# A change to a kernel

A Trainium2 kernel in Tile. Each change is traced through the code before it is run; then its result is given, and at the end why.

## The inputs

From the reference program:

~~~python
D_MODEL = 1024
BATCH = 1
SEQ = 1024
DEPTH = 1
HEAD_DIM = 64
SSM_WIDTH = 3 * D_MODEL // 8
FFT_WIDTH = D_MODEL // 4
ATT_WIDTH = D_MODEL - SSM_WIDTH - FFT_WIDTH
SSM_GROUP = 16
SSM_GROUPS = SSM_WIDTH // SSM_GROUP
SSM_STATE = 64
FFT_HEADS = FFT_WIDTH // HEAD_DIM
N_Q_HEADS = ATT_WIDTH // HEAD_DIM
N_KV_HEADS = 2
GQA_GROUP = N_Q_HEADS // N_KV_HEADS
KV_WIDTH = N_KV_HEADS * HEAD_DIM
IN_WIDTH = SSM_WIDTH + FFT_WIDTH + ATT_WIDTH + 2 * KV_WIDTH
WINDOW = 128
BLOCK = 128
KV_SPAN = 3 * BLOCK
D_FF = ((8 * D_MODEL // 3 + 255) // 256) * 256
DT_MIN = 1e-3
DT_MAX = 1e-1
RMS_EPS = 1e-6
NEG_INF = -1e30
N_ATT_HEADS = 8
ATT_HEAD_DIM = 64
ATT_WIDTH_2 = N_ATT_HEADS * ATT_HEAD_DIM
KV_LATENT = 128
IDX_HEADS = 4
IDX_DIM = 64
TOPK_MAX = 256
Q_BLOCK = 128
N_MLP_GROUPS = 8
MLP_GROUP_DIM = 64
MLP_WIDTH = N_MLP_GROUPS * MLP_GROUP_DIM
CHUNK = 128
MIX_WIDTH = ATT_WIDTH_2 + MLP_WIDTH
D_FF_2 = 2816
DEEPNORM_ALPHA = float((2 * DEPTH) ** 0.25)
LN_EPS = 1e-5
def setup_inputs(seed=0):
    out = dict(first_inputs(seed))
    for name, value in second_inputs(seed + 1).items():
        if name != "x":
            out[name + "_2"] = value
    return out
def setup_inputs(seed=0):
    import zlib
    import numpy as np
    out = dict(_drawn_inputs(seed))
    spreads = {}
    factors = {'lam_re': 6.665, 'kv_norm_g_2': 2.704}
    for name, (base, spread) in spreads.items():
        noise = np.random.default_rng([zlib.crc32(name.encode()), seed]).standard_normal(out[name].shape)
        drawn = base * np.exp(spread * noise) if base else spread * noise
        out[name] = __import__('jax').numpy.asarray(drawn.astype(out[name].dtype))
    for name, factor in factors.items():
        out[name] = (out[name] * factor).astype(out[name].dtype)
    return out
~~~

## The kernel

This version passes the check below. Parts that the changes do not touch are left out, as marked.

~~~python
from contextlib import ExitStack, contextmanager
import numpy as np
import concourse.bass as bass
import concourse.tile as tile
from concourse import mybir
F32 = mybir.dt.float32
F32R = mybir.dt.float32r
I32 = mybir.dt.int32
AF = mybir.ActivationFunctionType
OP = mybir.AluOpType
AX = mybir.AxisListType.X
S = 1024
D = 1024
KT = 8
NF = 22
FF = 2816
ALPHA = float(2.0 ** 0.25)
LN_EPS = 1e-5
RMS_EPS = 1e-6
LAG = 2
TOPK_ORDER = [7, 3, 2, 6, 5, 4]
class Kern:
    def __init__(self, tc, A, C, out, ctx):
        self.tc, self.nc, self.A, self.C, self.out = tc, tc.nc, A, C, out
        self.later = []
        self.cst = ctx.enter_context(tc.tile_pool(name="cst", bufs=1))
        self.xt = ctx.enter_context(tc.tile_pool(name="xt", bufs=1))
        self.accp = ctx.enter_context(tc.tile_pool(name="accp", bufs=1))
        self.dram = ctx.enter_context(tc.tile_pool(name="dram", bufs=1, space=bass.MemoryType.DRAM))
        self.psA = ctx.enter_context(tc.tile_pool(name="psA", bufs=2, space=bass.MemoryType.PSUM))
        self.psB = ctx.enter_context(tc.tile_pool(name="psB", bufs=4, space=bass.MemoryType.PSUM))
        self.xh = self.xt.tile([128, KT, S], F32R, name="xh")
        self.xl = self.xt.tile([128, KT, S], F32R, name="xl")
        self.acc = self.accp.tile([128, 8, 1024], F32, name="acc")
        self.ident = self.cst.tile([128, 128], F32, name="ident")
        self.nc.sync.dma_start(out=self.ident, in_=C["ident"])
    @contextmanager
    def weights(self, raws, parts, raws_first=False):
        with self.tc.tile_pool(name="wp", bufs=1, reuse_waits="tile", side="right") as self.wp:
            self.n_raw, self.n_part = raws, parts
            if raws_first:
                self.raw([128, 2048])
            self.part(0, [128, 1024])
            self.part(1, [128, 1024])
            yield
    def bankA(self, shape, dt=F32):
        return self.psA.tile(shape, dt, name="bA", tag="bA")
    def bankB(self, shape, dt=F32):
        return self.psB.tile(shape, dt, name="bB", tag="bB")
    def copy(self, out, in_, scale=None):
        if scale is None:
            self.nc.scalar.activation(out=out, in_=in_, func=AF.Copy)
        else:
            self.nc.scalar.activation(out=out, in_=in_, func=AF.Copy, scale=scale)
    def tt(self, out, a, b, op):
        self.nc.vector.tensor_tensor(out=out, in0=a, in1=b, op=op)
    def ts(self, out, a, s1, op0, s2=None, op1=None):
        if op1 is None:
            self.nc.vector.tensor_scalar(out=out, in0=a, scalar1=s1, scalar2=None, op0=op0)
        else:
            self.nc.vector.tensor_scalar(out=out, in0=a, scalar1=s1, scalar2=s2, op0=op0, op1=op1)
    def stt(self, out, a, s, b, op0, op1):
        self.nc.vector.scalar_tensor_tensor(out=out, in0=a, scalar=s, in1=b, op0=op0, op1=op1)
    def split(self, hi, lo, src):
        self.copy(hi, src)
        self.tt(lo, src, hi.bitcast(F32), OP.subtract)
    def mm3(self, out, wh, wl, xh, xl, start, stop):
        mm = self.nc.tensor.matmul
        mm(out, lhsT=wh, rhs=xh, start=start, stop=False)
        mm(out, lhsT=wh, rhs=xl, start=False, stop=False)
        mm(out, lhsT=wl, rhs=xh, start=False, stop=stop)
    def acc_tile(self, t, n=None):
        a = self.acc[:, t, :]
        return a if n is None else a.rearrange("p (n d) -> p n d", n=n)
    def raw(self, shape):
        return self.wp.tile(list(shape), F32, name="wr", tag="wr", bufs=self.n_raw)
    def load_cols(self, w, c0, n=256, eng=None):
        r = self.raw([128, KT, n])
        (eng or self.nc.sync).dma_start(out=r, in_=w[:, c0:c0 + n].rearrange("(k p) c -> p k c", p=128))
        return r
    def load_rows(self, w, r0, n=2):
        r = self.raw([128, n, 1024])
        self.nc.sync.dma_start(out=r, in_=w[r0:r0 + n * 128, :].rearrange("(k p) c -> p k c", p=128))
        return r
    def wsplit(self, src, shape):
        h, l = self.parts(shape)
        with self.tc.high_priority():
            self.split(h, l, src)
        return h, l
    def part(self, i, shape, dt=F32):
        return self.wp.tile(list(shape), dt, name="wpart", tag=("wh", "wl")[i], bufs=self.n_part)
    def parts(self, shape):
        return self.part(0, shape, F32R), self.part(1, shape, F32R)
    def rsqrt(self, pool, v, n, tag, y=None):
        if y is None:
            y = pool.tile([128, n], F32, name="rs_y", tag=tag + "y", bufs=2)
        t = pool.tile([128, n], F32, name="rs_t", tag=tag + "t", bufs=2)
        self.ts(t.bitcast(I32), v.bitcast(I32), 1, OP.logical_shift_right)
        self.ts(y.bitcast(I32), t.bitcast(I32), -1.0, OP.mult, float(0x5f3759df), OP.add)
        z = pool.tile([128, n], F32, name="rs_z", tag=tag + "z", bufs=2)
# ... lines 101 to 110 left out
    def down(self, gs, ws, first, after, tiles=range(8)):
        nc, acc = self.nc, self.acc
        for t in tiles:
            tk = slice(t * 128, (t + 1) * 128)
            for half in range(2):
                cols = slice(half * 512, half * 512 + 512)
                ps = self.bankB([128, 512])
                for j in range(2):
                    (gh, gl), (h, l) = gs[j], ws[j]
                    nc.tensor.matmul(ps, lhsT=gh[:, tk], rhs=h[:, cols], start=j == 0, stop=False)
                    nc.tensor.matmul(ps, lhsT=gh[:, tk], rhs=l[:, cols], start=False, stop=False)
                    nc.tensor.matmul(ps, lhsT=gl[:, tk], rhs=h[:, cols], start=False, stop=j == 1)
                if first:
                    self.copy(acc[:, t, cols], ps)
# ... lines 125 to 129 left out
    def flush(self, t):
        while self.later and self.later[0][0] <= t:
            self.later.pop(0)[1]()
    def ffn(self, up, loads, w2, first, after, cut, early=None):
        def w2s(rd):
            return [self.wsplit(rd[:, j, :], [128, 1024]) for j in range(2)]
# ... lines 136 to 167 left out
    def gparts(self, pool):
        return (pool.tile([128, S], F32R, name="gh", tag="gh", bufs=3),
                pool.tile([128, S], F32R, name="gl", tag="gl", bufs=3))
    def hf(self, pool):
        return pool.tile([128, 2, 256], F32, name="hf", tag="hf", bufs=2)
    def t4(self, pool, bufs):
        return pool.tile([128, 1024], F32, name="t4", tag="t4", bufs=bufs)
    def swiglu(self, w1, w3, w2, ln, last, spill=None, early=None):
        tc, nc = self.tc, self.nc
        xh, xl = self.xh, self.xl
        with tc.tile_pool(name="ff", bufs=1, reuse_waits="tile") as pool:
            def up(f, r1, r3):
# ... lines 180 to 182 left out
                def step(half):
                    if not us:
                        us.extend(self.wsplit(r[:, :, j * 128:(j + 1) * 128], [128, KT, 128]) for r in (r1, r3))
                    cols = slice(half * 512, half * 512 + 512)
                    ps = self.bankA([128, 2, 512])
                    for i, (h, l) in enumerate(us):
# ... lines 189 to 202 left out
    def ln_rows(self, ln, scale=1.0):
        rows = self.raw([128, 2, 1024])
        for i in range(2):
            self.nc.gpsimd.dma_start(out=rows[:, i, :], in_=self.A[ln[i]].to_broadcast([128, 1024]))
        if scale != 1.0:
            self.copy(rows, rows, scale=scale)
        return rows[:, 0, :], rows[:, 1, :]
    def ln_apply(self, out, t, g, b, stats):
        z = self.acc[:, t, :]
        self.stt(out, z, stats[0][:, t, 0:1], g, OP.subtract, OP.mult)
        self.stt(out, out, stats[1][:, t:t + 1], b, OP.mult, OP.add)
    def ln_tail(self, pool, ln, eps, last, bufs=5):
        nc, acc = self.nc, self.acc
        gb = []
        mv = self.cst.tile([128, 8, 2], F32, name="mv", tag="mv", bufs=2)
        rstd = self.cst.tile([128, 8], F32, name="rstd", tag="rstd", bufs=2)
        self.stats = (mv, rstd)
        def after(t):
            st = pool.tile([128, 2, 6], F32, name="bst", tag="bst", bufs=2)
# ... lines 222 to 228 left out
            v = pool.tile([128, 2], F32, name="lnv", tag="lnv", bufs=2)
# ... lines 230 to 245 left out
    def vectors(self, parts, eng, pool):
        m = sum(k for _, k in parts)
        name = parts[0][0]
        cols = self.cst.tile([128, m], F32, name="cols_" + name)
        rows = pool.tile([m, 128], F32, name="rows_" + name)
# ... lines 251 to 258 left out
    def small_vectors(self):
        self.ones = self.cst.tile([128, 128], F32, name="ones")
        self.nc.vector.memset(self.ones, 1.0)
        self.col_at = {}
        self.vectors([("c", 8), ("g_pre_mix", 8), ("b_ada", 48)], self.nc.sync, self.cst)
    def col(self, name, k, n=1):
        return self.col_at[name][:, k:k + n]
    def mod_load(self, j, k, r, n=2, eng=None):
        (eng or self.nc.gpsimd).dma_start(out=r, in_=self.A["w_ada"][0, k * 128:(k + n) * 128, j * 1024:(j + 1) * 1024]
                               .rearrange("(k p) c -> p k c", p=128))
    def mod_add(self, a, r, k):
        for i in range(2):
            cc = self.col("c", k + i)
            if k + i == 0:
                self.ts(a, r[:, i, :], cc, OP.mult)
            else:
                self.stt(a, r[:, i, :], cc, a, OP.mult, OP.add)
    def mod_sum(self, j, out, a):
        ps = self.bankB([128, 8])
        for m in range(8):
            self.nc.tensor.matmul(ps[:, m:m + 1], lhsT=a[:, m * 128:(m + 1) * 128], rhs=self.ones[:, 0:1],
                                  start=True, stop=True)
        self.tt(out, ps, self.col("b_ada", 8 * j, 8), OP.add)
    def mod_steps(self, j, a, tile, eng=None):
        for k in range(0, KT, 2):
            r = tile()
            self.mod_load(j, k, r, 2, eng or self.nc.sync)
            self.mod_add(a, r, k)
            yield
    def mod_first(self, sh, sc, pool):
# ... lines 289 to 297 left out
        for k in range(0, KT, 2):
            r1.append(pool.tile([128, 2, 1024], F32, name="wa", tag="wa", bufs=2))
            self.mod_load(1, k, r1[-1])
        yield
        a = pool.tile([128, 1024], F32, name="moda")
        cb = pool.tile([128, 8, 128], F32, name="modc")
# ... lines 304 to 322 left out
    def mod_row(self, g, gain, pool, name):
        self.tt(g, g, self.col(gain, 0, 8), OP.mult)
        ps = self.bankB([8, 128])
        self.nc.tensor.transpose(ps, g, self.ident)
        r = pool.tile([8, 128], F32, name="mrow", tag="mrow", bufs=2)
        self.copy(r, ps)
        d = self.dram.tile([1, 1024], F32, name=name)
        self.nc.gpsimd.dma_start(out=d.rearrange("o (r p) -> (o r) p", p=128), in_=r)
        return d
    def to_xt(self, xs, pair, xh, xl, pool, scale=None, bias=None, n=KT, at=0):
        nc = self.nc
        tk = slice(pair * 256, pair * 256 + 256)
# ... lines 335 to 349 left out
    def sumsq(self, out, x, junk):
        self.nc.scalar.activation(out=junk, in_=x, func=AF.Square, accum_out=out)
    def ssm_params(self, pool, tp):
        nc, A, tc = self.nc, self.A, self.tc
        tt, ts, stt = self.tt, self.ts, self.stt
        N = 24
        self.Bb = pool.tile([128, 2, N, 16], F32, name="Bb")
        self.PC = pool.tile([128, 2, N, 9], F32, name="PC")
        self.PB = pool.tile([128, 2, N, 8], F32, name="PB")
        self.Ta = pool.tile([128, 2, N, 16], F32, name="Ta")
        self.Tb = pool.tile([128, 2, N, 8], F32, name="Tb")
        self.rho = pool.tile([128, N], F32, name="rho")
        self.Ct = pool.tile([128, 3, 12, 16], F32, name="Ct")
        self.dsk = pool.tile([32, 12, 16], F32, name="dsk")
        n_t = [0]
        def tmp(dt=F32, shape=(128, N)):
            n_t[0] += 1
            return tp.tile(list(shape), dt, name=f"sp{n_t[0]}")
# ... lines 368 to 390 left out
        if True:
# ... lines 392 to 401 left out
            MAGIC = 12582912.0
# ... lines 403 to 459 left out
            PW = tmp(shape=(128, 2, N, 9))
# ... lines 461 to 465 left out
            def cmul(o, a, b, u, v):
                tt(u, a, b[0], OP.mult)
                tt(v, a[:, ::-1], b[1], OP.mult)
                tt(o[:, 0], u[:, 0], v[:, 0], OP.subtract)
                tt(o[:, 1], u[:, 1], v[:, 1], OP.add)
            def grow(T, at, m, b):
                cmul(T[:, :, :, at + m:at + 2 * m], T[:, :, :, at:at + m],
                     tuple(z[:, None, :, None].to_broadcast([128, 2, N, m]) for z in b), ub[:, :, :, :m],
                     vb[:, :, :, :m])
# ... lines 475 to 531 left out
    def ssm_input(self, b, ps, up):
        up = up.rearrange("p (s c) -> p s c", s=8)
        self.copy(up, ps.rearrange("p (c s) -> p s c", s=8)[:, ::-1, :])
        Ud = self.dram.tile([8, 16, 8, 128], F32, name=f"Ud{b}")
        self.nc.gpsimd.dma_start(out=Ud.rearrange("g c s k -> (g c) s k"), in_=up)
        return Ud
    def ssm(self, b, Ud, pool, yT):
        nc, tt = self.nc, self.tt
        q0, n0 = 4 * b, 8 * b
        n8 = slice(n0, n0 + 8)
        def T(shape, tag):
            return pool.tile(shape, F32, name=tag, tag=tag)
# ... lines 544 to 570 left out
        WC = T([128, 2, 2, 4, 9, 16], "WC")
        BD = Tz.rearrange("p a b -> p (a b)")[:, 0:512].rearrange("p (r n c) -> p r n c", r=2, n=8)
# ... lines 573 to 576 left out
        for d in range(2):
# ... lines 578 to 583 left out
            tt(w2, Ci, Pi, OP.mult)
            tt(WC[:, d, 0], WC[:, d, 0], w2, OP.subtract)
            tt(WC[:, d, 1], Cn, Pi, OP.mult)
            tt(w2, Ci, Pr, OP.mult)
            tt(WC[:, d, 1], WC[:, d, 1], w2, OP.subtract)
        G = T([32, 4, 15, 16], "Gy")
        for qq in range(0, 4, 2):
            ps = self.bankB([32, 2, 2, 8, 16])
            for i in range(2):
                q = qq + i
                for d in (1, 0):
                    sl = slice(1, 9) if d == 1 else slice(0, 8)
                    for ri in range(2):
                        nc.tensor.matmul(ps[:, i, d].rearrange("p s c -> p (s c)"), lhsT=BD[:, ri, 4 * d + q, :],
# ... lines 598 to 605 left out
        Gd = self.dram.tile([4, 2, 16, 240], F32, name=f"Gd{b}")
# ... lines 607 to 610 left out
        RI = T([128, 2, 8, 128], "RI")
        R, I = RI[:, 0], RI[:, 1]
        for d in range(2):
            s = slice(4 * d, 4 * d + 4)
            ps = [self.bankB([128, 4, 128]) for _ in range(2)]
            for ri in range(2):
# ... lines 617 to 621 left out
            co, si = cosT[:, s, :], sinT[:, s, :]
            sub, add = (OP.add, OP.subtract) if d == 0 else (OP.subtract, OP.add)
            tt(R[:, s, :], ps[0], co, OP.mult)
            tt(w, ps[1], si, OP.mult)
# ... lines 626 to 637 left out
        SS = T([128, 2, 8, 129], "WS")
        Sr, Si = SS[:, 0], SS[:, 1]
        for d in range(2):
            s = slice(4 * d, 4 * d + 4)
            w = T([128, 4, 128], "tmp")
            co, si = cosT[:, s, :], sinT[:, s, :]
            o = slice(1, 129) if d == 0 else slice(0, 128)
            z = 0 if d == 0 else 128
            sub, add = (OP.subtract, OP.add) if d == 0 else (OP.add, OP.subtract)
            nc.gpsimd.memset(SS[:, :, s, z:z + 1], 0.0)
            tt(Sr[:, s, o], R[:, s, :], co, OP.mult)
# ... lines 649 to 654 left out
        for gp in range(2):
            ps = self.bankB([128, 4, 8, 16])
            h = gp * 64
            for q in range(4):
                out = ps[:, q].rearrange("p t c -> p (t c)")
                nc.tensor.matmul(out, lhsT=U[:, 2 * q + gp, :], rhs=Tz[:, 2 * q + gp, :], start=True, stop=False)
                for d in range(2):
                    o = slice(0, 128) if d == 0 else slice(1, 129)
                    e = slice(1, 9) if d == 0 else slice(0, 8)
                    for ri, X in ((0, Sr), (1, Si)):
                        nc.tensor.matmul(out, lhsT=X[h:h + 64, 4 * d + q, o],
                                         rhs=WC[h:h + 64, d, ri, q, e, :].rearrange("p t c -> p (t c)"),
                                         start=False, stop=d == 1 and ri == 1)
            nc.scalar.activation(out=y[:, :, gp::2, :].rearrange("p t g c -> p g t c"), in_=ps,
                                 func=AF.Gelu_apprx_tanh)
        yv = yT.rearrange("p (c t) -> p c t", t=8)
        for t0 in (0, 4):
# ... lines 672 to 674 left out
            self.copy(yv[:, :, t0:t0 + 4], ps.rearrange("p t c -> p c t"))
    def ssm_glu(self, yT, ch, cl, wg, m):
        nc = self.nc
        ps = self.bankA([128, 2, 512])
        for h in range(2):
            for k in range(3):
                nc.tensor.matmul(ps[:, h, :], lhsT=wg[:, k, m * 128:(m + 1) * 128], rhs=yT[k][:, h * 512:(h + 1) * 512],
                                 start=k == 0, stop=k == 2)
        sg = self.part(0, [128, 1024])
        nc.scalar.activation(out=sg, in_=self.flat(ps), func=AF.Sigmoid)
        self.tt(sg, sg, yT[m], OP.mult)
        self.split(ch[:, m, :], cl[:, m, :], sg)
    def fft_weights(self, pool, tp):
        nc, C = self.nc, self.C
        self.cw = cw = pool.tile([128, 2, 2, 128], F32, name="cw")
        self.alt = pool.tile([128, 2], F32, name="alt")
        nc.gpsimd.dma_start(out=self.alt, in_=C["alt"])
        self.mid = pool.tile([128, 2, 2], F32, name="mid")
        nc.gpsimd.memset(cw, 0.0)
        wf = tp.tile([128, 2, 64], F32, name="wf")
        nc.gpsimd.dma_start(out=wf, in_=self.A["w_fft"][0].rearrange("(a h) d e -> (h d) a e", h=2))
        ph = tp.tile([128, 2, 128], F32, name="ph")
# ... lines 697 to 701 left out
        for h in range(2):
            r = slice(h * 64, h * 64 + 64)
            self.copy(cw[r, :, :, r], ps[r])
    def fft(self, fT, ch, cl):
        nc, C, tt = self.nc, self.C, self.tt
        cw = self.cw
# ... lines 708 to 713 left out
        for p in range(2):
            tt(fe[:, p, 1:512], fT[p][:, 1:512], fT[p][:, 1023:512:-1], OP.add)
            tt(fo[:, p, 1:512], fT[p][:, 1:512], fT[p][:, 1023:512:-1], OP.subtract)
            self.copy(fe[:, p, 0:1], fT[p][:, 0:1])
        nc.gpsimd.memset(fo[:, :, 0:1], 0.0)
# ... lines 719 to 736 left out
        for p in range(2):
            c = slice(p * 128, (p + 1) * 128)
            yb, ym = self.bankA([128, 2, 512]), self.bankB([128, 2])
            for j in range(4):
# ... lines 741 to 744 left out
            for i in range(2):
                nc.scalar.activation(out=y[:, i:512:2], in_=yb[:, 0, i::2], func=AF.Identity, bias=mid[:, p, i:i + 1])
            tt(y[:, 1023:512:-1], y[:, 1:512], yb[:, 1, 1:512], OP.add)
            tt(y[:, 0:512], y[:, 0:512], yb[:, 1, :], OP.subtract)
            nc.scalar.activation(out=y[:, 512:513], in_=ym[:, 0:1], func=AF.Identity, bias=mid[:, p, 0:1])
            self.split(ch[:, 3 + p, :], cl[:, 3 + p, :], y)
        yield
    def window(self, qT, kz, v, ch, cl, pool, tile, between, fill):
        nc, A, C = self.nc, self.A, self.C
        ba = pool.tile([128, 6, 384], F32, name="ba")
        nc.sync.dma_start(out=ba, in_=C["wbias"])
        sink = pool.tile([128, 6], F32, name="sink")
        nc.sync.dma_start(out=sink, in_=A["sink"].to_broadcast([128, 6]))
        kbs = [[m for m in (n - 1, n, n + 1) if 0 <= m < 8] for n in range(8)]
        Ps, sts = {}, {}
        def scores(n, hs):
            kb = kbs[n]
            W = 128 * len(kb)
            off = (kb[0] - n + 1) * 128
            if n not in Ps:
                Ps[n] = tile()
                sts[n] = pool.tile([128, 5, 6], F32, name="st", tag="st", bufs=3)
            for h in hs:
                kv, j = divmod(h, 3)
                ps = self.bankB([128, 384])
                nc.tensor.matmul(ps[:, :W], lhsT=qT[j][:, n * 128:(n + 1) * 128],
                                 rhs=kz[kv][:, kb[0] * 128:kb[0] * 128 + W], start=True, stop=True)
                nc.vector.tensor_tensor_reduce(out=Ps[n][:, h, :W], in0=ps[:, :W], in1=ba[:, h, off:off + W], scale=1.0,
                                               scalar=sink[:, h:h + 1], op0=OP.add, op1=OP.max,
                                               accum_out=sts[n][:, 0, h:h + 1])
        def exps(n):
            P, st, W = Ps[n], sts[n], 128 * len(kbs[n])
            self.ts(st[:, 1, :], st[:, 0, :], -1.0, OP.mult)
            self.tt(st[:, 2, :], sink, st[:, 0, :], OP.subtract)
            for h in range(6):
                p = P[:, h, :W]
                nc.scalar.activation(out=p, in_=p, func=AF.Exp, bias=st[:, 1, h:h + 1], accum_out=st[:, 3, h:h + 1])
            nc.scalar.activation(out=st[:, 2, :], in_=st[:, 2, :], func=AF.Exp)
        def norm(n):
            P, st, W = Ps[n], sts[n], 128 * len(kbs[n])
            self.tt(st[:, 3, :], st[:, 3, :], st[:, 2, :], OP.add)
            nc.vector.reciprocal(out=st[:, 4, :], in_=st[:, 3, :])
            for h in range(6):
                p = P[:, h, :W]
                self.ts(p, p, st[:, 4, h:h + 1], OP.mult)
        between[0]()
        between[1]()
        scores(0, range(6))
        exps(0)
        between[2]()
        norm(0)
        scores(1, range(6))
        exps(1)
        next(fill, None)
        norm(1)
        for n in range(8):
            P, kb, N = Ps[n], kbs[n], n + 2
            po = self.bankB([128, 3, 128])
            PTs = {}
            def turn(i):
                if i >= len(kb):
                    return
                pt = self.bankA([128, 6, 128])
                for h in range(6):
                    nc.tensor.transpose(pt[:, h, :], P[:, h, i * 128:(i + 1) * 128], self.ident)
                PTs[i] = pool.tile([128, 6, 128], F32, name="PT", tag="PT", bufs=3)
                self.copy(PTs[i], pt)
            def out(i):
                if i >= len(kb):
                    return
                for kv in range(2):
                    r = slice(kv * 64, kv * 64 + 64)
                    nc.tensor.matmul(po[r].rearrange("p j q -> p (j q)"), lhsT=v[:, kb[i], r],
                                     rhs=PTs[i][:, 3 * kv:3 * kv + 3, :].rearrange("p j q -> p (j q)"),
                                     start=i == 0, stop=i == len(kb) - 1)
            def ahead(a):
                if N < 8:
                    scores(N, (a, a + 1))
            turn(0)
            ahead(0)
            turn(1)
            out(0)
            ahead(2)
            turn(2)
            out(1)
            ahead(4)
            out(2)
            if N < 8:
                exps(N)
            tk = slice(n * 128, (n + 1) * 128)
            self.split(ch[:, 5:8, tk], cl[:, 5:8, tk], po)
            next(fill, None)
            if N < 8:
                norm(N)
    def proj(self, unit, xh, xl):
        h, l = unit
        ps = self.bankA([128, 2, 512])
        for half in range(2):
            c = slice(half * 512, half * 512 + 512)
            for k in range(KT):
                self.mm3(ps[:, half, :], h[:, k, :], l[:, k, :], xh[:, k, c], xl[:, k, c], k == 0, k == KT - 1)
        return ps
    def flat(self, ps):
        return ps.rearrange("p a n -> p (a n)")
    def first(self, gs, sh, pool):
# ... lines 850 to 855 left out
        mods = self.mod_first(sh, gs, pool)
        next(mods)
        def compute():
            next(mods)
            for p in range(2):
                self.first_norm([self.acc_tile(4 * p + t) for t in range(4)], pool,
                                [self.bankA([128, 1024]) for _ in range(4)])
            next(mods)
            self.stt(gs, gs, 1.0, self.col("g_pre_mix", 0, 8), OP.add, OP.mult)
            for h in range(2):
                for k in range(0, KT, 2):
                    for p in (2 * h, 2 * h + 1):
                        self.to_xt([self.acc_tile(2 * p + t)[:, k * 128:] for t in range(2)], p, xh, xl, pool,
                                   gs[:, k:], sh[:, k:], 2, k)
        return compute
    def mixer1(self):
# ... lines 872 to 874 left out
        f8 = lambda name: cst.tile([128, 8], F32, name=name)
        gs, sh, self.gs_f, self.sh_f = f8("gs_m"), f8("sh_m"), f8("gs_f"), f8("sh_f")
        with tc.tile_pool(name="py", bufs=1, reuse_waits="tile") as py:
            yT = [py.tile([128, 1024], F32, name=f"yT{b}") for b in range(3)]
            with self.weights(2, 2):
                with tc.tile_pool(name="fp", bufs=1, reuse_waits="tile") as fp:
                    with tc.tile_pool(name="p1", bufs=1, reuse_waits="tile") as pp:
                        with tc.tile_pool(name="sp", bufs=1, reuse_waits="tile") as sp:
                            with tc.tile_pool(name="n1", bufs=1, reuse_waits="tile") as pool:
                                params = self.ssm_params(pp, sp)
                                next(params)
                                self.small_vectors()
                                compute = self.first(gs, sh, pool)
                                wu = [self.load_cols(w, 0, 256, nc.gpsimd), self.load_cols(w, 256, 128, nc.gpsimd)]
                                next(params)
                                next(params)
                                compute()
                                next(params)
                                next(params)
                            self.fft_weights(fp, sp)
                            self.vectors([("g_post_mix", 8), ("g_pre_ffn", 8), ("g_post_ffn", 8), ("ln1_g_2", 8),
                                          ("ln1_b_2", 8), ("ln2_g_2", 8), ("ln2_b_2", 8)], nc.gpsimd, sp)
                        def unit(r, j):
                            return self.flat(self.proj(self.wsplit(r[:, :, j * 128:(j + 1) * 128], [128, KT, 128]), xh, xl))
# ... lines 899 to 901 left out
                        with tc.tile_pool(name="ssm", bufs=1, reuse_waits="tile") as pool:
                            for b in range(3):
                                self.ssm(b, Ud[b], pool, yT[b])
                            ch, cl = xh, xl
                            kz = [self.acc_tile(3), self.acc_tile(4)]
                            fT = [self.acc_tile(5), self.acc_tile(6)]
# ... lines 908 to 914 left out
                            for i in range(2):
                                a, z = slice(i * 64, i * 64 + 64), slice(64 - i * 64, 128 - i * 64)
                                self.copy(kz[i][a], ps[a])
                                nc.gpsimd.memset(kz[i][z], 0.0)
# ... lines 919 to 925 left out
                            for j in (1, 2, 0):
                                h, l = self.parts([128, KT, 128])
                                with tc.high_priority():
                                    for i, rr in enumerate((ra, rb)):
                                        c = slice(i * 64, i * 64 + 64)
                                        self.split(h[:, :, c], l[:, :, c], rr[:, :, j * 64:j * 64 + 64])
                                self.copy(qT[j], self.flat(self.proj((h, l), xh, xl)), scale=0.125)
                            fft = self.fft(fT, ch, cl)
                    with tc.tile_pool(name="att", bufs=1, reuse_waits="tile") as pool:
                        ma = [pool.tile([128, 1024], F32, name=f"ma{j}") for j in range(3)]
                        pts = [pool.tile([128, 6, 128], F32, name="PT", tag="PT", bufs=3) for _ in range(3)]
                        def probs():
                            return pool.tile([128, 6, 384], F32, name="P", tag="P", bufs=3)
                        def fill():
                            for j in (1, 2):
                                yield from self.mod_steps(2 + j, ma[j], lambda: self.raw([128, 2, 1024]))
                        E = mybir.EngineType
                        with tc.manual_schedule(engines={E.DVE, E.PE, E.Activation}):
                            next(fft)
                            for _ in self.mod_steps(2, ma[0], lambda: probs().rearrange("p h k -> p (h k)")[:, :2048]
                                                    .rearrange("p (a c) -> p a c", a=2), nc.gpsimd):
                                pass
                            next(fft)
                            wg = pool.tile([128, 3, 384], F32, name="wg")
                            nc.sync.dma_start(out=wg, in_=A["w_glu"][0].rearrange("(k p) c -> p k c", p=128))
                            self.window(qT, kz, v, ch, cl, pool, probs,
                                        [lambda m=m: self.ssm_glu(yT, ch, cl, wg, m) for m in range(3)], fill())
                        gt = pool.tile([128, 8], F32, name="gt")
                        for j, o in enumerate((gt, self.sh_f, self.gs_f)):
# ... lines 955 to 957 left out
    def first_norm(self, xs, pool, junk=None):
        ss = pool.tile([128, len(xs)], F32, name="ss", tag="ss", bufs=2)
        for i, x in enumerate(xs):
            self.sumsq(ss[:, i:i + 1], x, junk[i] if junk else self.t4(pool, 2))
        self.ts(ss, ss, 1.0 / D, OP.mult, RMS_EPS, OP.add)
        r = self.rsqrt(pool, ss, len(xs), "fn")
        for i, x in enumerate(xs):
            self.ts(x, x, r[:, i:i + 1], OP.mult)
    def residual(self, y, gt, x, out, pool, tag, bufs=5, scratch=None):
        ss = pool.tile([128, 1], F32, name="rss", tag=tag + "s", bufs=2)
        if scratch is None:
            scratch = junk = self.t4(pool, bufs)
        else:
            junk = y
        self.sumsq(ss, y, scratch)
        self.ts(ss, ss, 1.0 / D, OP.mult, RMS_EPS, OP.add)
        r = self.rsqrt(pool, ss, 1, tag)
        self.stt(junk, y, r[:, 0:1], gt, OP.mult, OP.mult)
        self.tt(out, junk, x, OP.add)
    def mixer1_out(self):
        tc, nc, A = self.tc, self.nc, self.A
        ch, cl = self.xh, self.xl
        w = A["w_out"][0]
        self.x1d = self.dram.tile([S, D], F32, name="x1d")
        with tc.tile_pool(name="wo", bufs=1, reuse_waits="tile") as pool:
            W = {}
            order = (3, 4, 5, 6, 7, 0, 1, 2)
            for n in range(0, KT, 2):
                r = (pool.tile([128, 2, 1024], F32, name="ws", tag="ws", bufs=1) if n < 4 else self.raw([128, 2, 1024]))
# ... lines 987 to 993 left out
                for i, k in enumerate(order[n:n + 2]):
                    if n < 4:
                        W[k] = self.wsplit(r[:, i, :], [128, 1024])
                    else:
                        W[k] = (pool.tile([128, 1024], F32R, name=f"oh{k}"), pool.tile([128, 1024], F32R, name=f"ol{k}"))
                        self.split(*W[k], r[:, i, :])
            gt = self.raw([128, 1024])
            nc.gpsimd.dma_start(out=gt, in_=self.gt_row.to_broadcast([128, 1024]))
            xs = []
            for t in range(8):
                x = self.acc_tile(t)
                nc.gpsimd.dma_start(out=x, in_=A["x"][0, t * 128:(t + 1) * 128, :])
                tk = slice(t * 128, (t + 1) * 128)
                ps = self.bankA([128, 2, 512])
                for half in range(2):
                    c = slice(half * 512, half * 512 + 512)
                    for i, k in enumerate(order):
                        h, l = W[k]
                        nc.tensor.matmul(ps[:, half, :], lhsT=ch[:, k, tk], rhs=h[:, c], start=i == 0, stop=False)
                        nc.tensor.matmul(ps[:, half, :], lhsT=ch[:, k, tk], rhs=l[:, c], start=False, stop=False)
                        nc.tensor.matmul(ps[:, half, :], lhsT=cl[:, k, tk], rhs=h[:, c], start=False, stop=i == 7)
                self.residual(self.flat(ps), gt, x, x, pool, "r1", 2)
                nc.gpsimd.dma_start(out=self.x1d[tk, :], in_=x)
                xs.append(x)
                if t % 2:
                    self.first_norm(xs[t - 1:t + 1], pool)
                    self.later.append((t + LAG, lambda t=t: self.to_xt(xs[t - 1:t + 1], t // 2, ch, cl, pool, self.gs_f,
                                                                       self.sh_f)))
                self.flush(t)
            self.flush(99)
    def ffn1(self):
# ... lines 1025 to 1027 left out
        with tc.tile_pool(name="ffc", bufs=1, reuse_waits="tile") as pool:
            cw = pool.tile([128, 176], F32, name="cw")
            rows = pool.tile([88, 2, 128], F32, name="cwr")
# ... lines 1031 to 1038 left out
            def conv(u, ps, j, a, e):
                nc.scalar.activation(out=u[:, a:e], in_=ps[:, a:e], func=AF.Identity, scale=cw[:, 44 + j:45 + j],
                                     bias=cw[:, 132 + j:133 + j])
                b = max(a, 1)
                self.stt(u[:, b:e], ps[:, b - 1:e - 1], cw[:, j:j + 1], u[:, b:e], OP.mult, OP.add)
                self.stt(u[:, b - 1:e - 1], ps[:, b:e], cw[:, 88 + j:89 + j], u[:, b - 1:e - 1], OP.mult, OP.add)
# ... lines 1045 to 1048 left out
                def mm(i, half):
                    c = slice(half * 512, half * 512 + 512)
                    h, l = us[i]
                    for k in range(KT):
                        self.mm3(ps[i][:, half, :], h[:, k, :], l[:, k, :], xh[:, k, c], xl[:, k, c], k == 0,
                                 k == KT - 1)
                def glu(a, e):
                    g, v = uv
                    nc.scalar.activation(out=g[:, a:e], in_=g[:, a:e], func=AF.Gelu_apprx_tanh)
                    self.tt(g[:, a:e], g[:, a:e], v[:, a:e], OP.mult)
                    self.split(gh[:, a:e], gl[:, a:e], g[:, a:e])
                def begin():
                    us.extend(self.wsplit(r[:, :, j:j + 128], [128, KT, 128]) for r in (rg, rv))
# ... lines 1062 to 1075 left out
                def one():
                    begin()
                    for i, c in enumerate((f, NF + f)):
                        ps.append(self.bankA([128, 2, 512]))
                        mm(i, 0)
                        uv.append(self.t4(pool, 5))
                        conv(uv[i], self.flat(ps[i]), c, 0, 512)
                    glu(0, 384)
                def two():
                    for i, c in enumerate((f, NF + f)):
                        mm(i, 1)
                        conv(uv[i], self.flat(ps[i]), c, 512, 1024)
                    glu(384, 1024)
# ... lines 1089 to 1091 left out
            def early(f):
                if f == 0:
                    ma.append(pool.tile([128, 1024], F32, name="ma"))
                    for _ in self.mod_steps(5, ma[0], lambda: self.raw([128, 2, 1024])):
                        pass
                elif f == 8:
                    g = pool.tile([128, 8], F32, name="gt")
                    self.mod_sum(5, g, ma[0])
                    self.gt_row = self.mod_row(g, "g_post_ffn", pool, "gt_f")
            gt = []
            scr = pool.tile([128, 1024], mybir.dt.bfloat16, name="scr")
            def tail(t):
                if t == 0:
                    gt.append(self.raw([128, 1024]))
                    nc.gpsimd.dma_start(out=gt[0], in_=self.gt_row.to_broadcast([128, 1024]))
                x = self.t4(pool, 5)
                nc.gpsimd.dma_start(out=x, in_=self.x1d[t * 128:(t + 1) * 128, :])
                self.residual(acc[:, t, :], gt[0], x, x, pool, "r2", scratch=scr)
                self.copy(acc[:, t, :], x, scale=2.0 * ALPHA)
                pair.append(x)
                if t % 2:
                    xs = pair[-2:]
                    self.later.append((t + LAG, lambda: self.to_xt(xs, t // 2, xh, xl, pool)))
            self.ffn(up, lambda f: (self.load_cols(wu, f * 128), self.load_cols(wu, FF + f * 128)), A["w_down"][0],
                     True, tail, 3, early)
    def mixer2(self):
# ... lines 1118 to 1120 left out
        tt, ts, stt, copy = self.tt, self.ts, self.stt, self.copy
# ... lines 1122 to 1126 left out
        with tc.tile_pool(name="p2", bufs=1, reuse_waits="tile") as p2:
            cc = self.raw([128, 2048])
            cn, cT = cc[:, :1024].rearrange("p (t c) -> p t c", t=8), cc[:, 1024:]
            wi = p2.tile([128, 8, 4], F32, name="wi")
            with tc.tile_pool(name="p3", bufs=1, reuse_waits="tile") as p3:
                sc = p3.tile([128, n], F32, name="sc")
                caus = p3.tile([128, 3, 128], F32, name="caus")
                nc.gpsimd.dma_start(out=caus, in_=C["caus"])
                t4 = [p3.tile([128, 1024], F32, name=f"q{i}", tag=f"q{i}") for i in range(4)]
# ... lines 1136 to 1155 left out
                junk = p3.tile([128, 1024], mybir.dt.bfloat16, name="junk")
                c0 = p3.tile([128, 6], F32, name="c0")
                def count(b, out, v, op):
                    nc.vector.tensor_scalar(out=junk[:, :(b + 1) * 128], in0=sc[:, off[b]:off[b] + (b + 1) * 128],
                                            scalar1=v, scalar2=None, op0=op, op1=OP.add, accum_out=out)
                for b in range(2, 8):
                    W = (b + 1) * 128
                    s = sc[:, off[b]:off[b] + W]
                    for hd in range(4):
# ... lines 1165 to 1169 left out
                        rl = p3.tile([128, 1024], F32, name="rl", tag="rl", bufs=2)
# ... lines 1171 to 1184 left out
                kvg = p2.tile([128, 128], F32, name="kvg")
# ... lines 1186 to 1189 left out
                ss = p2.tile([128, 8], F32, name="css")
# ... lines 1191 to 1199 left out
                gb = p3.tile([128, 1024], F32, name="ggb", tag="rl", bufs=2)
# ... lines 1201 to 1243 left out
    def topk(self, sc, off, caus, c0, count, pool):
        nc = self.nc
        tt, ts, stt = self.tt, self.ts, self.stt
        B = TOPK_ORDER
# ... lines 1248 to 1250 left out
        nt = pool.tile([128, 18], F32, name="nt")
        nc.gpsimd.dma_start(out=nt, in_=self.C["nt511"])
        n = [0]
        def sm(m=6, dt=F32):
            n[0] += 1
            return pool.tile([128, m], dt, name=f"tk{n[0]}")
        junk2 = pool.tile([128, 1024], mybir.dt.bfloat16, name="junk2")
# ... lines 1258 to 1262 left out
        def flip(i, b):
            if i < 3:
                ts(sl[b], sl[b], sg[:, i:i + 1], OP.mult)
            else:
                self.copy(sl[b], sl[b], scale=sg[:, i:i + 1])
            tt(dg[b], dg[b], keep, OP.min)
# ... lines 1269 to 1287 left out
        for g in range(2):
# ... lines 1289 to 1308 left out
            for i, b in enumerate(gB):
                W = (b + 1) * 128
                e = pool.tile([128, 1024], F32, name="tke", tag="rl", bufs=2)
                cum = pool.tile([128, 1024], F32, name="tkc", tag="rl", bufs=2)
# ... lines 1313 to 1318 left out
    def gmlp(self, pool, wr, gb):
        nc, A, C, acc = self.nc, self.A, self.C, self.acc
        wsT = pool.tile([128, 8, 128], F32, name="wsT")
# ... lines 1322 to 1324 left out
        br = pool.tile([8, 128], F32, name="bsr")
        nc.gpsimd.dma_start(out=br, in_=A["gmlp_bs_2"][0])
        tri = pool.tile([128, 128], F32, name="tri")
# ... lines 1328 to 1332 left out
        bs = pool.tile([128, 8], F32, name="bs")
# ... lines 1334 to 1336 left out
        mv = pool.tile([128, 8, 2], F32, name="gmv")
        for t in range(8):
            st = pool.tile([128, 6], F32, name="gst", tag="gst", bufs=2)
            nc.vector.bn_stats(out=st, in_=acc[:, t, 512:])
            nc.vector.bn_aggr(out=mv[:, t, :], in_=st)
        v = pool.tile([128, 8], F32, name="gv")
# ... lines 1343 to 1359 left out
    def sparse(self, sc, off, caus, cn, cT, wuv, pool):
        nc, acc, xh, xl = self.nc, self.acc, self.xh, self.xl
        for b in [0, 1] + TOPK_ORDER:
            W = (b + 1) * 128
            tk = slice(b * 128, (b + 1) * 128)
            po = self.bankB([128, 4, 128])
            for hh in range(2):
                P = [self.part(hd % 2, [128, 1024]) for hd in range(4)]
                st = pool.tile([128, 4, 4], F32, name="sst", tag="sst", bufs=2)
# ... lines 1369 to 1391 left out
                for m in range(b + 1):
# ... lines 1393 to 1395 left out
                    if m % 2 == 0:
                        PT = pool.tile([128, 2, 512], F32, name="PT", tag="rl", bufs=2)
                    self.copy(PT[:, m % 2, :], pt.rearrange("p a b -> p (a b)"))
                    nc.tensor.matmul(pl, lhsT=cn[:, m, :], rhs=PT[:, m % 2, :], start=m == 0, stop=m == b)
                ol = pool.tile([128, 4, 128], F32, name="ol", tag="rl", bufs=2)
# ... lines 1401 to 1406 left out
    def mixer2_out(self):
# ... lines 1408 to 1410 left out
        with tc.tile_pool(name="wo2", bufs=1, reuse_waits="tile") as pool:
            W = []
            for k in range(0, KT, 2):
                r = self.load_rows(w, k * 128)
                for i in range(2):
                    if k + i < 4:
                        W.append(self.wsplit(r[:, i, :], [128, 1024]))
                    else:
                        h = pool.tile([128, 1024], F32R, name=f"oh{k + i}")
                        l = pool.tile([128, 1024], F32R, name=f"ol{k + i}")
# ... lines 1421 to 1442 left out
    def run(self):
        A = self.A
        self.mixer1()
        with self.weights(3, 4, True):
            self.rest()
    def rest(self):
        A = self.A
        self.mixer1_out()
        self.ffn1()
        self.x2d = self.dram.tile([S, D], F32, name="x2d")
# ... lines 1453 to 1456 left out
        def early(f):
            if f:
                return
            g, b = self.ln_rows(("ln2_g_2", "ln2_b_2"), 2.0 * ALPHA)
            for t in range(8):
                self.ln_apply(self.acc[:, t, :], t, g, b, stats)
        self.swiglu(A["ffn2_w1_2"][0], A["ffn2_w3_2"][0], A["ffn2_w2_2"][0], ("ln3_g_2", "ln3_b_2"), True,
                    early=early)
def constants():
# ... lines 1466 to 1474 left out
    alt = np.tile((-1.0) ** np.arange(128)[:, None], (1, 2))
# ... lines 1476 to 1484 left out
    return {
        "caus": caus,
        "nt511": np.concatenate([last + q - 510, np.tile(np.repeat([[-1, -2]], 3), (128, 1)),
                                 np.tile(last + 128 + [0, 0, 0, 1, 1, 1], (128, 1))], 1).astype(f),
        "tri": (kk[:, None] <= kk[None, :]).astype(f),
        "ident": np.eye(128, dtype=f),
        "m16": np.tile(np.eye(16, dtype=f), (2, 1)),
# ... lines 1492 to 1495 left out
_INS = [
# ... lines 1497 to 1502 left out
def kernel(**inputs):
# ... lines 1504 to 1508 left out
    A = {n: nc.dram_tensor("in_" + n, a.shape, F32, kind="ExternalInput").ap() for n, a in arrays.items()}
    C = {n: nc.dram_tensor("const_" + n, a.shape, F32, kind="ExternalInput").ap() for n, a in consts.items()}
    out = nc.dram_tensor("out", (1, S, D), F32, kind="ExternalOutput").ap()
# ... lines 1512 to 1519 left out
~~~

## The check

Each version is built for the chip and then run in the instruction-level simulator with its race detector on. The run must end, and the outputs must be finite and agree with the reference within bounds. A version can fail by a data race, a semaphore race, a deadlock, NaN or inf, wrong values, a read of memory that it has not written, or a refusal by the build. The simulator fills memory that was never written with NaN and refuses most reads of bytes that still belong to an earlier tile. Tile gives a tile its slot at its first write; tiles of one tag take their slots in the order in which the code first writes them, while other ready work may be reordered; a deadlock over slots is found when the kernel is built.

## Change 1, to the kernel above

~~~diff
--- before.py
+++ after.py
@@ -1,4 +1,5 @@
 from contextlib import ExitStack, contextmanager
+from functools import partial
 import numpy as np
 import concourse.bass as bass
 import concourse.tile as tile
@@ -772,14 +773,19 @@
                 nc.vector.tensor_tensor_reduce(out=Ps[n][:, h, :W], in0=ps[:, :W], in1=ba[:, h, off:off + W], scale=1.0,
                                                scalar=sink[:, h:h + 1], op0=OP.add, op1=OP.max,
                                                accum_out=sts[n][:, 0, h:h + 1])
-        def exps(n):
-            P, st, W = Ps[n], sts[n], 128 * len(kbs[n])
+        def offsets(n):
+            st = sts[n]
             self.ts(st[:, 1, :], st[:, 0, :], -1.0, OP.mult)
             self.tt(st[:, 2, :], sink, st[:, 0, :], OP.subtract)
-            for h in range(6):
+        def exps(n, hs):
+            if n > 7:
+                return
+            P, st, W = Ps[n], sts[n], 128 * len(kbs[n])
+            for h in hs:
                 p = P[:, h, :W]
                 nc.scalar.activation(out=p, in_=p, func=AF.Exp, bias=st[:, 1, h:h + 1], accum_out=st[:, 3, h:h + 1])
-            nc.scalar.activation(out=st[:, 2, :], in_=st[:, 2, :], func=AF.Exp)
+            if 5 in hs:
+                nc.scalar.activation(out=st[:, 2, :], in_=st[:, 2, :], func=AF.Exp)
         def norm(n):
             P, st, W = Ps[n], sts[n], 128 * len(kbs[n])
             self.tt(st[:, 3, :], st[:, 3, :], st[:, 2, :], OP.add)
@@ -790,13 +796,13 @@
         between[0]()
         between[1]()
         scores(0, range(6))
-        exps(0)
+        offsets(0)
+        exps(0, range(6))
         between[2]()
         norm(0)
         scores(1, range(6))
-        exps(1)
-        next(fill, None)
-        norm(1)
+        offsets(1)
+        low = None
         for n in range(8):
             P, kb, N = Ps[n], kbs[n], n + 2
             po = self.bankB([128, 3, 128])
@@ -821,21 +827,28 @@
                 if N < 8:
                     scores(N, (a, a + 1))
             turn(0)
+            exps(n + 1, (0, 1))
+            turn(1)
             ahead(0)
-            turn(1)
+            if low:
+                low()
+            exps(n + 1, (2, 3))
             out(0)
+            turn(2)
             ahead(2)
-            turn(2)
+            exps(n + 1, (4, 5))
             out(1)
             ahead(4)
+            if N < 8:
+                offsets(N)
             out(2)
-            if N < 8:
-                exps(N)
-            tk = slice(n * 128, (n + 1) * 128)
-            self.split(ch[:, 5:8, tk], cl[:, 5:8, tk], po)
             next(fill, None)
-            if N < 8:
-                norm(N)
+            if n < 7:
+                norm(n + 1)
+            d = ch[:, 5:8, n * 128:(n + 1) * 128]
+            self.copy(d, po)
+            low = partial(self.tt, cl[:, 5:8, n * 128:(n + 1) * 128], po, d.bitcast(F32), OP.subtract)
+        low()
     def proj(self, unit, xh, xl):
         h, l = unit
         ps = self.bankA([128, 2, 512])
~~~

### Trace

1. The hunks, in order.
 - The import adds `partial`.
 - `exps` splits. `offsets(n)` holds the two DVE writes to `st[:,1]` and `st[:,2]`. `exps(n, hs)` holds the ACT exponentials of the heads in `hs`, returns for n > 7, and does the `st[:,2]` exponential only when 5 is in `hs`.
 - Prologue: `offsets(0)`, `exps(0, range(6))`, then `offsets(1)`. It loses `exps(1)`, one `next(fill, None)` and `norm(1)`.
 - Loop: `turn`, `exps(n + 1, ...)`, `ahead`, `out` are reordered, `offsets(N)` is added, and `norm(N)` becomes `norm(n + 1)`.
 - The split of `po` becomes a copy now and a subtract (`low`) in the next trip. This touches tags bA, bB, P, PT, st and the regions `ch[:,5:8]`, `cl[:,5:8]`.

2. Are the softmax steps of each block still complete and in order?
 - Block 0: scores, `offsets(0)`, six exponentials with 5 in `range(6)`, `norm(0)`, then `turn(0)` of trip 0.
 - Block 1: `scores(1, range(6))` and `offsets(1)` in the prologue. Trip 0 calls `exps(1,(0,1))`, `(2,3)`, `(4,5)`; the last one also exponentiates `st[:,2]`. `norm(1)` follows, and trip 1 transposes P1.
 - Block 4: trip 2 has N = 4, with scores in pairs (0,1), (2,3), (4,5), then `offsets(4)` after `ahead(4)`, so all six maxima exist. Trip 3 does its exponentials and `norm(4)`. Trip 4 reads it.
 - Block 7: trip 5 scores it and takes offsets; trip 6 exponentiates and norms. Trip 7 calls `exps(8, ...)`, which returns before `Ps[8]` is looked up, and `if n < 7` skips the norm.
 - Every block gets each stage exactly once.

3. Does the lost `next(fill, None)` lose part of `ma[1]` or `ma[2]`? `mod_steps` loops `for k in range(0, KT, 2)`, four times, and yields after `mod_add`. `fill` runs it for j = 1 and 2, hence eight yields. The old code had 1 + 8 = 9 calls, the ninth only ending the generator. The new code has 8 calls, one per trip. The eighth executes load and add with k = 6 for j = 2 before it yields. Both accumulators are complete, with no call to spare.

4. Is `po` still what `low` reads?
 - `partial` binds `po`, the `cl` slice and `d.bitcast(F32)` at creation, so rebinding `po` or `d` in the next trip changes nothing.
 - Trip 0 has `low = None` and skips. Trip 1 runs low of block 0, trip 4 that of block 3, trip 7 that of block 6, and the final `low()` runs block 7. All eight 128-column pieces of `cl` are written.
 - Operands are PSUM po as one input and SBUF float32 as the other, the same forms as in `split`. The Trainium skill's PSUM page allows one PSUM tensor input per VectorE instruction, which holds.
 - The subtract reads `d`, which the ACT copy writes earlier in code, so the tracked dependency also orders the two readers of po's bank.

5. Can the longer life of `po` lock up tag bB, four buffers, under `manual_schedule`?
 - First writes in trip n go: S0, S1 (`ahead(0)`), po(n) (`out(0)`), S2, S3, S4, S5. The older po(n-1) is live until `low`, which sits on DVE behind the two score reductions.
 - At S0 and S1, the live tiles are po(n-1) plus up to two new scores: 3. At po(n), even before `low` has run: 4 of 4. `low` itself waits only for the previous trip's ACT copy, and nothing later on PE.
 - At S2, po(n-1) and the earlier scores must go; DVE frees S0, S1 and po(n-1) with work whose inputs PE has already issued. S3 to S5 then share three slots beside po(n).
 - Would a strict ring of slots break it? S5 is the fourth first write after po, so a ring would want po's slot before `out(2)`. The old loop has that same order S0, S1, po, S2 to S5 with po read after them, and it passes the build, so slots come from whatever is free. No cycle is found.

6. Tag bA, two buffers of two banks: a [128,6,128] float32 tile takes 3072 bytes.
 - PE now issues `turn(0)`, `turn(1)`, then later `turn(2)`. The third needs PT0's ACT copy, which is first on ACT in the trip. PT1's copy stands behind `exps(n+1,(0,1))`, whose inputs are the scores and offsets of trip n-1. No backward wait arises.
 - The order on PE after `turn(1)` is S0, S1, `out(0)`; that needs PT0 only. `out(1)` needs PT1, whose copy precedes `exps(2,3)`. `out(2)` needs PT2, whose copy precedes `exps(4,5)`.

7. Tags PT, P and st, three each.
 - PT: trip n's three tiles are read by `out(0..2)` before trip n+1's first copy in code order. `out(0)` comes before `turn(2)`, so at most three are live.
 - P: in trip n, blocks n, n+1 and n+2 are live. Ps[n+2] is first written at `ahead(0)`, after all transposes of block n-1 in the previous trip. Three of three.
 - st: block n's tile was last used by `norm(n)` in trip n-1, so blocks n+1 and n+2 make two.

8. Edge trips. n = 0 has `kb` [0,1] and n = 7 has [6,7]: `turn(2)` and `out(2)` return at once, and `out(1)` has stop set. n = 6 and 7 have N = 8, 9: `ahead` and `offsets(N)` are guarded. In trip 6 `exps(7, ...)` uses W = 256, matching its scores.

9. Could the ACT copies between exponentials disturb sums or order? Each head's Exp has its own `accum_out` column `st[:,3,h]`. The Trainium skill's ScalarE activation tables page says that the accumulator output adds the fp32 results along the free dimension, and its ScalarE page says copy is in every table set. `norm(n+1)` reads the whole `st[:,3,:]`, so it depends on all six. DVE read-after-write pairs, such as the multiply after the reciprocal, are tracked and get waits.

10. Does delayed `cl` writing meet a reader or alias? Inside the window `qT`, `kz` and `v` are the attention operands; `kz` is `acc_tile(3)` and `acc_tile(4)`. The allocations of `qT` and `v` are left out, but the `cl` bytes written are the same as before. The reader is `mixer1_out`, after the last `low()`. `ssm_glu` and `fft` write other k rows (0 to 4).

11. Weighing: softmax stages, fill count, slots, edges and bindings all close. The riskiest access is the deferred read of `po` by `low` while new bB tiles are taken. It closes on `low = partial(self.tt, cl[:, 5:8, ...], po, ...)`, run before trip n+1's `out(0)`, with a peak of four. The forecast is a pass; the remaining doubt is a build-time slot cycle.

Verdict before the run: it passes the check (chance of passing: 90 in 100).

### Result

The version passed the check.

## Why change 1 passed

A near version read memory that it had not written, or went out of bounds:

~~~text
RuntimeError: Attempt to read data for psum tensor bB_2314 (id: 117) accessed memory that's potentially conflicting with
  - bB_2296 (line 49, 
~~~

From that version to this one:

~~~diff
--- before.py
+++ after.py
@@ -1,3 +1,4 @@
 from contextlib import ExitStack, contextmanager
+from functools import partial
 import numpy as np
 import concourse.bass as bass
@@ -847,5 +848,5 @@
             d = ch[:, 5:8, n * 128:(n + 1) * 128]
             self.copy(d, po)
-            low = lambda: self.tt(cl[:, 5:8, n * 128:(n + 1) * 128], po, d.bitcast(F32), OP.subtract)
+            low = partial(self.tt, cl[:, 5:8, n * 128:(n + 1) * 128], po, d.bitcast(F32), OP.subtract)
         low()
     def proj(self, unit, xh, xl):
~~~

The riskiest spot is the delayed subtract. `low` is created at the end of trip n and called in trip n+1, after `po = self.bankB([128, 3, 128])` has rebound `po` and before `out(0)` writes the new tile. `low = partial(self.tt, cl[...], po, d.bitcast(F32), OP.subtract)` evaluates its arguments on creation, so it keeps block n's `po`, `d` and `cl` slice.

The near version's `lambda` looks up `n`, `po` and `d` when called. In trip 1 it therefore reads trip 1's `po`, which no matmul has written, while `d` is still block 0's and the `cl` slice is block 1's. The message fits: reading psum tensor `bB_2314` touched memory potentially conflicting with `bB_2296`, an earlier tile of tag bB. That `bB_2314` is trip 1's `po` is likely; the message does not say so. The deciding rule is Python's late binding in a closure, seen in the code; the refused read comes from the message.

Slots hold too. When the new `po` takes its slot, at most the old `po`, two scores and the new `po` are live, which is the four buffers of bB. `low` precedes `out(0)` and `ahead(2)` in the code, so the old `po` has its last reader before a fifth tile is needed.

On a chip. No chip run of this version is shown, and a pass in the simulator leaves that open.

The trace in hindsight. The forecast was right. Step 4 decided it: it names the early binding of `po`, the `cl` slice and `d.bitcast(F32)`, and steps through blocks 0, 3, 6 and 7. Step 5 adds the peak of four bB tiles. Recounted, step 3 holds: eight yields against nine old and eight new calls. Step 5's inference that slots come from whatever is free, rather than from a ring, rested on the old loop building; the pass settles the doubt about a build-time slot cycle for this version. Step 10 left the allocations of `qT` and `v` open because those lines are left out; the simulator's pass shows no harmful overlap there.

To carry over. When a loop's last operation is postponed into the next trip through a closure, check for each captured name whether it is bound at creation or looked up at the call, and whether the loop rebinds it in between.
